# A change to a kernel

A Trainium2 kernel in raw Bass. Each change is traced through the code before it is run; then its result is given, and at the end why.

## The inputs

From the reference program:

~~~python
D_MODEL = 1024
BATCH = 1
SEQ = 256
DEPTH = 2
MEM_LEN = 256
N_MIXERS = 2
N_LAYERS_A = (DEPTH + 1) // 2
N_LAYERS_B = DEPTH // 2
MEM_HEADS = 4
MEM_HEAD_DIM = 128
MEM_W = MEM_HEADS * MEM_HEAD_DIM
CHUNK = 128
A_WIDTH = D_MODEL
A_GROUPS = 8
A_GROUP_DIM = A_WIDTH // A_GROUPS
MLA_HEADS = 8
Q_LORA = 512
KV_LORA = 256
NOPE_DIM = 128
ROPE_DIM = 64
V_DIM = 128
QK_DIM = NOPE_DIM + ROPE_DIM
ROPE_BASE = 10000.0
Q_BLOCK = 128
N_GROUPS = 4
EXPERTS_PER_GROUP = 8
N_EXPERTS = N_GROUPS * EXPERTS_PER_GROUP
TOP_K = 2
EXPERT_FF = 256
TOKEN_BLOCK = 2048
EPS = 1e-6
N_A_LAYERS = (DEPTH + 1) // 2
N_B_LAYERS = DEPTH // 2
HEAD_DIM = 64
ATTN_SCALE = HEAD_DIM ** -0.5
A_DILATED = ((128, 1), (512, 4), (2048, 16))
A_N_GROUPS = 3
A_HEADS_PER_GROUP = D_MODEL // HEAD_DIM
A_HEADS = A_N_GROUPS * A_HEADS_PER_GROUP
A_GROUP_WIDTH = A_HEADS_PER_GROUP * HEAD_DIM
A_IN_COLS = A_N_GROUPS * 3 * A_GROUP_WIDTH
B_HEADS = D_MODEL // HEAD_DIM
B_WIDTH = B_HEADS * HEAD_DIM
def setup_inputs(seed=0):
    out = dict(first_inputs(seed))
    for name, value in second_inputs(seed + 1).items():
        if name != "x":
            out[name + "_2"] = value
    return out
def setup_inputs(seed=0):
    import zlib
    import numpy as np
    out = dict(_drawn_inputs(seed))
    spreads = {}
    factors = {'mem_norm_g': 3.932,
     'mem_qn_g': 2.844,
     'mem_kn_g': 4.848,
     'b_q_norm_g': 5.319,
     'b_kv_norm_g': 2.891,
     'b_qn_g': 3.58,
     'b_kn_g': 3.843,
     'moe_b_group': 5.043,
     'moe_b_expert': 4.476,
     'b_ada_2': 2.771,
     'norm_mix_2': 8.0,
     'norm_ffn_2': 3.989,
     'rel_bias_2': 4.653,
     'a_q_norm_2': 8.0,
     'a_k_norm_2': 8.0,
     'b_f_bias_2': 41.877,
     'b_q_norm_2': 8.0,
     'b_k_norm_2': 8.0,
     'router_group_b_2': 8.0,
     'router_expert_b_2': 8.0}
    for name, (base, spread) in spreads.items():
        noise = np.random.default_rng([zlib.crc32(name.encode()), seed]).standard_normal(out[name].shape)
        drawn = base * np.exp(spread * noise) if base else spread * noise
        out[name] = __import__('jax').numpy.asarray(drawn.astype(out[name].dtype))
    for name, factor in factors.items():
        out[name] = (out[name] * factor).astype(out[name].dtype)
    return out
~~~

## The kernel

This version passes the check below. Parts that the changes do not touch are left out, as marked.

~~~python
from contextlib import ExitStack
import numpy as np
import concourse.bass as bass
from concourse import mybir
F32 = mybir.dt.float32
F32R = mybir.dt.float32r
I32 = mybir.dt.int32
BF16 = mybir.dt.bfloat16
ALU = mybir.AluOpType
ACT = mybir.ActivationFunctionType
X = mybir.AxisListType.X
P = 128
T = 256
TT = T // P
D = 1024
KT = D // P
# ... lines 17 to 22 left out
BANK = 512
S2 = 2 * T
WIN = 64
LIMIT = WIN
FIRST_DOWN = 2
class Signal:
    def __init__(self, sem):
        self.sem = sem
        self.base = 0
    def at(self, n):
        return self.sem, self.base + n
    def passed(self, n):
        self.base += n
# ... lines 36 to 71 left out
        self.sem, self.n = sem, 0
# ... lines 73 to 77 left out
    out, at = [], 0
# ... lines 79 to 83 left out
def build(nc, A, out, stop=99):
    ctx = ExitStack()
    with ctx:
        def sem(name):
            return ctx.enter_context(nc.semaphore(name))
        names = {}
        def sig(name):
            if name not in names:
                names[name] = Signal(sem(name))
            return names[name]
        uniq = [0]
        def sbuf(stack, name, shape, dt=F32):
            uniq[0] += 1
            return stack.enter_context(nc.sbuf_tensor(f"{name}_{uniq[0]}", shape, dt))
# ... lines 98 to 104 left out
        PS = ctx.enter_context(nc.psum_tensor("PS", [P, 8, BANK], F32))
# ... lines 106 to 108 left out
        def weight(name, k, widths):
            first = len(stream.chunks)
# ... lines 111 to 122 left out
        def weight_amid(name, k, widths, ada, ada_last=0):
            first = len(stream.chunks)
# ... lines 125 to 131 left out
        def experts(name, n, aside=0):
            first = len(stream.chunks)
# ... lines 134 to 142 left out
        c_bout = weight_amid("b_w_out", 12, [512] * 2, [1, 1])
        c_moe1 = experts("moe1", 32, FIRST_DOWN)
# ... lines 145 to 152 left out
        catT = sbuf(ctx, "catT", [P, 12, T])
# ... lines 154 to 163 left out
        ada_out = sbuf(ctx, "ada_out", [P, 96])
# ... lines 165 to 167 left out
        before = sbuf(ctx, "before", [P, P], BF16)
# ... lines 169 to 217 left out
        def col(name, n=1, off=0):
            a = col_at[name] + off
            return cols[:, a:a + n]
# ... lines 221 to 255 left out
        def rms_rows(src, xn, junk):
            def on_act(act):
                for t in range(TT):
                    alink(nc.scalar.activation(junk[:], src[:, t, :], ACT.Square, accum_out=stat[:, 0, t:t + 1]))
                nc.scalar.copy(stat[:, 0, 2:4], stat[:, 0, 0:2]).then_inc(sq_ready.sem, 1)
# ... lines 261 to 273 left out
        def keep_busy(bank, n):
            for _ in range(n):
                nc.tensor.matmul(PS[:, bank, :], zero[:, 0:P], zero[:], start=True, stop=True)
        def norm_to_T(src, gain, shift, dst, keep=None, normed=False):
# ... lines 278 to 316 left out
            xt_ready.passed(4)
        def ada_part(dve, c, part, give_back=True):
            dve.wait_ge(*stream.landed(ada_at[c]))
            w = stream.view(ada_at[c], 8)
            dlink(nc.vector.tensor_scalar(part, w[:, 0, :], silu_c[:, 0:1], None, ALU.mult))
            for k in range(1, KT):
                dlink(nc.vector.scalar_tensor_tensor(part, w[:, k, :], silu_c[:, k:k + 1], part, ALU.mult, ALU.add))
            if give_back:
                nc.vector.sem_inc(chunk_used, 1)
        def modulation(l, n, halves):
            lo, hi = n
            dlink(nc.vector.tensor_tensor(mod[:, l, lo:hi], ada_out[:, 48 * l + lo:48 * l + hi], col("b_ada_2", hi - lo, 48 * l + lo), ALU.add))
            for w in halves:
                at, name = ((8, "norm_mix_2"), (32, "norm_ffn_2"))[w]
                nc.vector.scalar_tensor_tensor(mod_gain[:, l, w, :], mod[:, l, at:at + 8], 1.0, col(name, 8, 8 * l), ALU.add, ALU.mult)
        def ada_sums(n, part, first=0):
            for i in range(first, n):
# ... lines 334 to 346 stand in the diff
                pieces.append([(o, min(cut, w - o)) for o in range(0, w, cut)])
            rows_ready, rows_taken, gate_made = sig("rows_ready"), sig("rows_taken"), sig("gate_made")
            units = []
            base = 0
            for c, w in enumerate(widths):
                for t in range(TT):
                    for o, n in pieces[c]:
                        units.append((c, t, o, n, base))
                base += w
            with nc.Block() as block:
                @block.sync
                def _(sp):
                    if aside:
                        aside["sync"](sp)
                    if router is not None:
                        wr, br = router_weights(router)
                        nc.sync.dma_start(wr, A[f"wr{router}"]).then_inc(r_loaded.sem, 16)
                        nc.sync.dma_start(br, A[f"br{router}"].partition_broadcast(P)).then_inc(r_loaded.sem, 16)
                    stream.issue(nc, sp, first + len(widths) + n_ada)
                    if aside:
                        sp.wait_ge(*bias_stored.at(16))
                @block.tensor
                def _(pe):
                    if aside:
                        aside["tensor"](pe)
                    if gate is not None:
                        for j in range(KT):
                            last = nc.tensor.matmul(PS[:, 6 + j // 4, (j % 4) * P:(j % 4 + 1) * P],
                                                    gate[:, j:j + 1].to_broadcast([P, P]), ident[:], start=True, stop=True)
                        last.then_inc(gate_made.sem, 1)
# ... lines 377 to 383 stand in the diff
                        for j in range(k):
# ... lines 385 to 392 stand in the diff
                        eng.sem_inc(chunk_used, 1)
                @block.scalar
                def _(act):
                    if router is not None:
                        nc.scalar.activation(stat[:, 2, 30:31], ones_f[:, 0:1], ACT.Sqrt)
                    for i, (c, t, o, n, b) in enumerate(units):
                        if i % 2 == 0 or evac.only == "act":
                            if evac.only != "dve":
                                act.wait_ge(*rows_ready.at(i + 1))
                                if not (evac.only and sum(ada)):
                                    free_chunk(nc.scalar, i)
                                if i % 2 and evac.only:
                                    act.wait_ge(*rows_taken.at(i))
                                evac(nc.scalar, b + o, n, t, PS[:, i % 8, 0:n]).then_inc(rows_taken.sem, 1)
                    if aside:
                        aside["scalar"](act)
                @block.vector
                def _(dve):
                    done = 0
                    if gate is not None:
                        dve.wait_ge(*gate_made.at(1))
                        dlink(nc.vector.tensor_copy(grow[:], PS[:, 6:8, :].rearrange("p b n -> p (b n)")))
                    if aside:
                        aside["vector"](dve)
                    for i, (c, t, o, n, b) in enumerate(units):
                        if i == 0 or units[i - 1][0] != c:
                            for _ in range(ada[c]):
                                ada_part(dve, ada0 + done, part[:, done, :])
                                done += 1
                                nc.vector.sem_inc(part_ready.sem, 1)
                            if ada_last:
                                ada_part(dve, ada0 + done, part[:, done, :], False)
                                done += 1
                                nc.vector.sem_inc(part_ready.sem, 1)
                        if i % 2 == 1 or evac.only == "dve":
                            if evac.only != "act":
                                dve.wait_ge(*rows_ready.at(i + 1))
                                free_chunk(nc.vector, i)
                                evac(nc.vector, b + o, n, t, PS[:, i % 8, 0:n]).then_inc(rows_taken.sem, 1)
                            elif sum(ada):
                                dve.wait_ge(*rows_ready.at(i + 1))
# ... lines 434 to 447 stand in the diff
        def copy_to(rows):
            def evac(eng, c, n, t, ps):
                if eng is nc.scalar:
                    return nc.scalar.copy(rows[:, t, c:c + n], ps)
                return nc.vector.tensor_copy(rows[:, t, c:c + n], ps)
            evac.only = None
            return evac
        def head_rms(z, groups, hd, rows_scaled=True):
            with ExitStack() as st:
# ... lines 457 to 474 left out
        def project_heads(srcT, first, jobs, aside=None):
            turns = [i for i, job in enumerate(jobs) if job["hd"]]
            with ExitStack() as st:
# ... lines 478 to 494 left out
                def _(pe):
# ... lines 496 to 506 left out
                    for i in range(len(jobs)):
                        pe.wait_ge(*stream.landed(first + i))
# ... lines 509 to 530 left out
                    return nc.vector.tensor_scalar(dst, ps, job["gain"], None, ALU.mult)
# ... lines 532 to 586 left out
        def project_heads_split(srcT, first, jobs, splits=3, rows=None, norm=None, side=None, load_last=None):
            turns = [i for i, job in enumerate(jobs) if job["hd"]]
            with ExitStack() as st:
# ... lines 590 to 617 left out
                def _(pool):
                    for k in range(KT):
                        pool.wait_ge(*(h_odd if k % 2 else h_even).at(k // 2 + 1))
                        nc.gpsimd.tensor_tensor(hs[:, 1, k, :], srcT[:, k, :], hs[:, 0, k, :].bitcast(F32), ALU.subtract).then_inc(h_low.sem, 1)
# ... lines 622 to 669 left out
                    return nc.vector.tensor_scalar(dst, ps, job["gain"], None, ALU.mult)
                @block.scalar
                def _(act):
                    def high(i, ks):
# ... lines 674 to 678 left out
                        for k in ks:
                            if i or k >= splits:
                                act.wait_ge(*w_used.at(KT * i + k - splits + 1))
                            nc.scalar.copy(wk[:, (KT * i + k) % splits, 0, :], w[:, k, :]).then_inc(w_high.sem, 1)
# ... lines 683 to 685 left out
                    for k in range(0, KT, 2):
# ... lines 687 to 689 left out
                        nc.scalar.copy(hs[:, 0, k, :], srcT[:, k, :]).then_inc(h_even.sem, 1)
# ... lines 691 to 719 left out
                def _(dve):
# ... lines 721 to 736 left out
                    for k in range(0, KT, 2):
# ... lines 738 to 741 left out
                        nc.vector.tensor_copy(hs[:, 0, k + 1, :], srcT[:, k + 1, :]).then_inc(h_odd.sem, 1)
# ... lines 743 to 817 left out
        def attention(heads, causal, key_bias=None, key_loaded=None, row_scale=None):
# ... lines 819 to 825 left out
            with ExitStack() as st:
# ... lines 827 to 919 left out
                def _(act):
                    for i in range(n + 2):
                        if i >= 2:
# ... lines 923 to 926 left out
                            nc.scalar.copy(pT[:, j % 2], PS[:, 4:6, 0:NB]).then_inc(pT_ready.sem, 1)
# ... lines 928 to 942 left out
        def dilated_attention(heads, bias, bias_load):
            n = len(heads) // 2
            with ExitStack() as st:
# ... lines 946 to 1063 left out
                def _(act):
# ... lines 1065 to 1070 left out
                    def take(i, j):
                        t, y, kt = PIECES[j]
                        act.wait_ge(*pT_moved.at(6 * i + j + 1))
                        nc.scalar.copy(pT[t][:, y, kt].rearrange("p s q -> p (s q)"), PS[:, 6 + j % 2, 0:3 * P]).then_inc(pT_ready.sem, 1)
# ... lines 1075 to 1085 left out
            for t in range(TT):
                for s, k in ((scores_ready, (n, 2 * n)[t]), (logits_ready, 2 * n), (exp_ready, n), (probs_ready, n)):
                    s[t].passed(k)
            for s, k in ((pT_moved, 6 * n), (pT_ready, 6 * n), (out_ready, n), (out_taken, n)):
                s.passed(k)
            for b in bias_loaded:
                b.passed(3 * 16 * n)
        def add_rows(gate):
            def evac(eng, c, n, t, ps):
                r = x[:, t, c:c + n]
                if gate is not None:
                    dlink(nc.vector.tensor_tensor(ps, ps, gate[:, c:c + n], ALU.mult))
# ... lines 1098 to 1111 stand in the diff
                slot_of = spare[:, 2 * S2:2 * S2 + E]
                xf = spare[:, 2 * S2 + 32:2 * S2 + 32 + 2 * KT * WIN].rearrange("p (b k s) -> p b k s", b=2, k=KT)
                xn_split = sbuf(st, "xn_split", [P, 2, TT, D], F32R)
                gather = sbuf(st, "gather", [P, TT, S2], F32R)
# ... lines 1116 to 1128 left out
                hs = sbuf(st, "hidden_cols", [P, 2, 2, WIN])
                tmp = picked = sbuf(st, "picked", [P, S2])
                weighed = sbuf(st, "weighed", [P, S2])
                back = sbuf(st, "back", [P, 2, T], F32R)
                slot_w = sbuf(st, "slot_w", [P, 2, 1])
                aside = FIRST_DOWN if m < 2 else 0
                first_down = sbuf(st, "first_down", [P, aside, PIECE]) if aside else None
                down_loaded = sig("first_down_loaded")
# ... lines 1137 to 1157 left out
                ct_ready, ct_sb, c_stored = sig("combT_ready"), sig("combT_taken"), sig("comb_stored")
# ... lines 1159 to 1163 left out
                y_high, y_low, combined, y_ready = sig("y_high"), sig("y_low"), sig("y_combined"), sig("y_ready")
                x_added, out_stored = sig("x_added"), sig("out_stored")
# ... lines 1166 to 1172 left out
                def down_weights(e):
                    w = first_down[:, e, :] if e < aside else stream.raw(piece(e, 2))
                    return w.rearrange("p (k f) -> p k f", k=2)
                def down_landed(e):
                    return down_loaded.at(16 * aside) if e < aside else stream.landed(piece(e, 2))
                def fits(eng):
                    return eng.value_load(table[0:1, 32:33], min_val=0, max_val=1)
                def window_of(eng, e):
                    return eng.value_load(table[0:1, e:e + 1], min_val=0, max_val=S2)
                @block.sync
                def _(sp):
                    stream.issue(nc, sp, first)
                    for e in range(aside):
                        nc.sync.dma_start(first_down[:, e, :], A[f"moe{m}"][e][:, 2 * PIECE:3 * PIECE]).then_inc(down_loaded.sem, 16)
                    stream.issue(nc, sp, first + 3 * E - aside)
                    if then == "store":
                        for t in range(TT):
                            sp.wait_ge(*x_added.at(t + 1))
                            nc.sync.dma_start(out[:, t, :], x[:, t, :]).then_inc(out_stored.sem, 16)
# ... lines 1192 to 1197 stand in the diff
                        for e in range(E):
                            start = window_of(nc.gpsimd, e)
                            if e == 0:
# ... lines 1201 to 1205 left out
                            nc.gpsimd.tensor_copy(xf[:, e % 2], xsT[:, :, bass.ds(start, WIN)]).then_inc(win_ready.sem, 1)
                        for j in range(4):
                            nc.gpsimd.sem_inc(cb_loaded[j].sem, 16 * (E // 4))
                        nc.gpsimd.sem_inc(c_stored.sem, 16)
                    with nc.gpsimd.Else():
                        pool.wait_ge(*ct_sb.at(1))
                        nc.gpsimd.dma_start(A["comb_dram"][0:E, :], combT).then_inc(c_stored.sem, 16)
                        pool.wait_ge(*c_stored.at(16))
# ... lines 1214 to 1219 left out
                def _(pe):
# ... lines 1221 to 1227 left out
                    if shift is not None:
                        for k in range(KT):
                            last = nc.tensor.matmul(PS[:, 5, 0:C], shift[:, k:k + 1].to_broadcast([P, P]), wr[:, k, 0:C], start=k == 0, stop=k == KT - 1)
# ... lines 1231 to 1237 left out
                    last.then_inc(r_ready.sem, 1)
                    if gate is not None:
                        for k in range(KT):
# ... lines 1241 to 1247 stand in the diff
                    nc.tensor.matmul(PS[:, 5, 32:32 + E], before[:], picks[:, 1, :], start=False, stop=True)
                    nc.tensor.matmul(PS[:, 5, 64:64 + E], ones_b[:], picks[:, 0, :], start=True, stop=False)
                    nc.tensor.matmul(PS[:, 5, 64:64 + E], ones_b[:], picks[:, 1, :], start=False, stop=True).then_inc(rank_ready.sem, 1)
                    keep_busy(3, 12)
                    def gathered(k, t):
                        for h in range(2):
                            last = nc.tensor.matmul(PS[:, XB[k % 6], :], xn_split[:, h, t, k * P:(k + 1) * P], gather[:, t, :],
                                                    start=t == 0 and h == 0, stop=t == TT - 1 and h == 1)
                        if t == TT - 1:
# ... lines 1257 to 1262 stand in the diff
                        for k in range(6):
                            gathered(k, t)
                    pe.wait_ge(*rank_made.at(1))
# ... lines 1266 to 1294 left out
                    def down_all(e):
# ... lines 1296 to 1304 left out
                        last.then_inc(chunk_used, 2 if e < aside else 3)
# ... lines 1306 to 1349 left out
                    with nc.tensor.If(fits(nc.tensor) > 0):
# ... lines 1351 to 1368 left out
                        nc.tensor.sem_inc(ct_ready.sem, 1)
                        pe.wait_ge(*combined.at(E))
                        nc.tensor.sem_inc(y_ready.sem, 1)
                    with nc.tensor.Else():
# ... lines 1373 to 1383 left out
                        last.then_inc(ct_ready.sem, 1)
# ... lines 1385 to 1387 left out
                        pe.wait_ge(*ct_sb.at(1))
# ... lines 1389 to 1398 left out
                        nc.tensor.sem_inc(y_ready.sem, 1)
                @block.scalar
                def _(act):
# ... lines 1402 to 1405 left out
                    nc.scalar.activation(stat[:, 2, 0:TT], stat[:, 1, 0:TT], ACT.Sqrt).then_inc(rt_ready.sem, 1)
                    act.wait_ge(*rs_ready.at(1))
                    for t in range(TT):
                        nc.scalar.activation(xn_split[:, 0, t], x[:, t, :], ACT.Copy, scale=rs[:, t:t + 1]).then_inc(xn_high.sem, 1)
# ... lines 1410 to 1415 stand in the diff
                    nc.scalar.activation(sc[:, 5, :], sc[:, 4, :], ACT.Exp).then_inc(exp_out.sem, 1)
                    for k in range(0, KT, 2):
                        act.wait_ge(*xs_ready.at(k + 1))
                        nc.scalar.activation(xsT[:, k, 0:S2], PS[:, XB[k % 6], :], ACT.Identity, scale=gain[:, k:k + 1],
                                             bias=shift[:, k:k + 1] if shift is not None else 0.0).then_inc(xs_taken_act.sem, 1)
                        if k == 4:
                            act.wait_ge(*rank_rows.at(1))
                            nc.scalar.copy(ranks, PS[:, 4, :]).then_inc(rank_rows_taken.sem, 1)
                    act.wait_ge(*weight_rows.at(1))
                    nc.scalar.copy(weights, PS[:, 5, :]).then_inc(weight_rows_taken.sem, 1)
                    act.wait_ge(*table_ready.at(1))
                    with nc.scalar.If(fits(nc.scalar) > 0):
                        def high(e):
                            act.wait_ge(*down_ready.at(e + 1))
                            if e >= aside:
# ... lines 1431 to 1435 left out
                        nc.scalar.sem_inc(ct_sb.sem, 1)
# ... lines 1437 to 1446 left out
                    with nc.scalar.Else():
                        act.wait_ge(*ct_ready.at(1))
                        nc.scalar.copy(combT, PS[0:E, 4, 0:T]).then_inc(ct_sb.sem, 1)
# ... lines 1450 to 1455 left out
                    if then == "norm":
                        nc.scalar.activation(stat[:, 2, 30:31], ones_f[:, 0:1], ACT.Sqrt)
                        for t in range(TT):
                            act.wait_ge(*x_added.at(t + 1))
# ... lines 1460 to 1464 left out
                def _(dve):
# ... lines 1466 to 1476 left out
                    def take_xt(b):
                        dve.wait_ge(*xt_ready.at(b + 1))
                        nc.vector.tensor_tensor(hT[:, 2 * b:2 * b + 2, :], PS[:, b, :].rearrange("p (k t) -> p k t", k=2),
                                                gain[:, 2 * b:2 * b + 2].unsqueeze(2).to_broadcast([P, 2, T]), ALU.mult).then_inc(xt_taken.sem, 1)
# ... lines 1481 to 1528 left out
                    dlink(nc.vector.scalar_tensor_tensor(slot_of, tot[:, 1, 0:E], col("lane_next"), w2[:, 0, 0:E], ALU.add, ALU.mult))
# ... lines 1530 to 1539 left out
                    for k in range(1, KT, 2):
                        dve.wait_ge(*xs_ready.at(k + 1))
                        if shift is None:
                            nc.vector.tensor_scalar(xsT[:, k, 0:S2], PS[:, XB[k % 6], :], gain[:, k:k + 1], None, ALU.mult).then_inc(xs_taken_dve.sem, 1)
                        else:
                            nc.vector.tensor_scalar(xsT[:, k, 0:S2], PS[:, XB[k % 6], :], gain[:, k:k + 1], shift[:, k:k + 1],
                                                    ALU.mult, ALU.add).then_inc(xs_taken_dve.sem, 1)
                    dve.wait_ge(*weight_made.at(1))
                    dlink(nc.vector.tensor_tensor(w1[:, :, 0:E], oh1[:, :, 0:E], b(sc[:, 3, :], E), ALU.mult))
                    dlink(nc.vector.tensor_tensor(w2[:, :, 0:E], oh2[:, :, 0:E], b(sc[:, 6, :], E), ALU.mult))
                    nc.vector.tensor_tensor(comb[:], w1[:, :, 0:E], w2[:, :, 0:E], ALU.add).then_inc(c_ready.sem, 1)
                    dve.wait_ge(*table_ready.at(1))
                    with nc.vector.If(fits(nc.vector) > 0):
                        def hidden(e):
                            dve.wait_ge(*silu_ready.at(e + 1))
                            nc.vector.tensor_tensor(hr[:, e % 2, 1, :], PS[:, 4 + e % 2, P:2 * P], hr[:, e % 2, 0, :], ALU.mult).then_inc(hid_ready.sem, 1)
                        def take_turned(e):
                            dve.wait_ge(*turned.at(e + 1))
# ... lines 1558 to 1589 left out
                    with nc.vector.Else():
                        dve.wait_ge(*rs_rows.at(1))
                        for k in range(KT):
                            nc.vector.tensor_tensor(hT[:, k, :], hT[:, k, :], PS[:, 6, 0:T], ALU.mult).then_inc(h_scaled.sem, 1)
                            dve.wait_ge(*h_scaled.at(k + 1))
                            nc.vector.tensor_scalar(hT[:, k, :], hT[:, k, :], shift[:, k:k + 1] if shift is not None else 0.0, None, ALU.add).then_inc(h_shifted.sem, 1)
                        for e in range(E):
# ... lines 1597 to 1603 left out
                            if e >= 2:
                                dve.wait_ge(chunk_used, first + 3 * (e - 1) - min(aside, e - 1))
                            nc.vector.tensor_tensor(hid[:, e % 2, :, :].rearrange("p f t -> p (f t)"), up[:, e % 2, :], sg[:, e % 2, :],
                                                    ALU.mult).then_inc(hid_ready.sem, 1)
                        dve.wait_ge(chunk_used, first + 3 * E - aside)
# ... lines 1609 to 1613 left out
                    dve.wait_ge(*y_ready.at(1))
                    if gate is not None:
                        for t in range(TT):
                            ps = PS[:, 2 * t:2 * t + 2, :].rearrange("p b n -> p (b n)")
                            dlink(nc.vector.tensor_tensor(ps, ps, grow[:], ALU.mult))
                            nc.vector.tensor_tensor(x[:, t, :], x[:, t, :], ps, ALU.add).then_inc(x_added.sem, 1)
                    else:
                        for t in range(TT):
                            ps = PS[:, 2 * t:2 * t + 2, :].rearrange("p b n -> p (b n)")
                            nc.vector.tensor_tensor(x[:, t, :], x[:, t, :], ps, ALU.add).then_inc(x_added.sem, 1)
                    if then == "norm":
# ... lines 1625 to 1627 left out
                        for t in range(TT):
                            dve.wait_ge(*x_added.at(t + 1))
                            nc.vector.tensor_scalar(x_normed[:, t, :], x[:, t, :], rs[:, t:t + 1], None, ALU.mult)
                for s in (gate_ready, up_ready, silu_ready, hid_ready, up_taken, win_ready, half_ready, z_ready, turned, turn_taken,
                          down_ready, picked_ready, back_ready, slot_w_ready, y_high, y_low, combined):
                    s.passed(E)
                norms = 2 if then == "norm" else 1
                for s, k in ((xt_ready, 4), (xt_taken, 4), (shift_row, shift is not None), (sq_ready, norms * TT), (ms_ready, norms), (rt_ready, norms),
                             (rs_ready, 1), (xn_high, TT), (xn_low, TT), (gate_made, gate is not None), (gate_taken, gate is not None),
# ... lines 1637 to 1643 stand in the diff
        ang_ready, t_made, t_done = sig("ang_ready"), sig("bias_made"), sig("bias_done")
        def table_on_pe(pe):
            nc.tensor.matmul(PS[0:48, 7, 0:384], tab[:], oh[:], start=True, stop=True).then_inc(t_made.sem, 1)
        def table_on_dve(dve):
# ... lines 1648 to 1682 left out
        def memory_keys():
            with ExitStack() as st:
# ... lines 1685 to 1739 left out
                def _(act):
# ... lines 1741 to 1747 left out
                    gain = col("mem_norm_g", 8)
                    for b in range(2):
                        act.wait_ge(*turned.at(b + 1))
                        for k in (2 * b, 2 * b + 1):
                            nc.scalar.activation(hT[:, k, :], PS[:, b, (k % 2) * T:(k % 2 + 1) * T], ACT.Copy, scale=gain[:, k:k + 1]).then_inc(taken_act.sem, 1)
# ... lines 1753 to 1775 left out
                    nc.scalar.copy(mkT[:, 0:2, :].rearrange("p h t -> p (h t)"), PS[:, 0, :]).then_inc(taken_act.sem, 1)
# ... lines 1777 to 1779 left out
                    gain = col("norm1_g", 8, 0)
# ... lines 1781 to 1785 left out
                def _(dve):
# ... lines 1787 to 1791 left out
                    gain = col("mem_norm_g", 8)
                    for b in range(2, 4):
                        dve.wait_ge(*turned.at(b + 1))
                        for k in (2 * b, 2 * b + 1):
                            nc.vector.tensor_scalar(hT[:, k, :], PS[:, b, (k % 2) * T:(k % 2 + 1) * T], gain[:, k:k + 1], None, ALU.mult).then_inc(taken_dve.sem, 1)
# ... lines 1797 to 1810 left out
                    gain = col("norm1_g", 8, 0)
# ... lines 1812 to 1821 left out
        class MemoryPart:
# ... lines 1823 to 1836 left out
            def passed(self):
                for s in (self.q_ready, self.q_taken, self.squared, self.scores_ready, self.bias_ready, self.exp_ready, self.probs_ready,
                          self.turned, self.pT_ready, self.out_ready, self.out_taken):
                    s.passed(2)
                for s in (self.sums_ready, self.mean_ready, self.root_ready, self.factor_ready):
                    s.passed(1)
# ... lines 1843 to 1899 left out
            def act_turned(self, act, i):
                act.wait_ge(*self.turned.at(i + 1))
                nc.scalar.copy(self.pT[:, i], self.banks(i)).then_inc(self.pT_ready.sem, 1)
# ... lines 1903 to 1936 left out
        if stop >= 1:
            with ExitStack() as st:
                v = sbuf(st, "v", [P, TT, D])
                uT = sbuf(st, "uT", [P, KT, T])
                part = sbuf(st, "ada_part", [P, 3, 768])
# ... lines 1942 to 1944 left out
                part_ready, ada_made, ada_taken = sig("ada_part_ready"), sig("ada_made"), sig("ada_taken")
# ... lines 1946 to 1964 left out
                def _(pe):
                    def gate(i):
# ... lines 1967 to 1985 left out
                    pe.wait_ge(*part_ready.at(1))
                    ada_sums(3, part).then_inc(ada_made.sem, 1)
# ... lines 1988 to 1991 left out
                    pe.wait_ge(*ada_taken.at(1))
# ... lines 1993 to 2008 left out
                    pe.wait_ge(*part_ready.at(2))
                    ada_sums(2, part).then_inc(ada_made.sem, 1)
                    for i in range(4):
# ... lines 2012 to 2016 left out
                        if i == 1:
                            pe.wait_ge(*ada_taken.at(2))
# ... lines 2019 to 2024 left out
                    pe.wait_ge(*part_ready.at(3))
                    pe.wait_ge(*o_taken.at(2))
                    ada_sums(1, part[:, 2:3]).then_inc(ada_made.sem, 1)
                @block.scalar
                def _(act):
                    def gate(i):
# ... lines 2031 to 2033 left out
                    for c in range(2):
                        for t in range(TT):
                            act.wait_ge(*v_ready.at(2 * c + t + 1))
                            nc.scalar.activation(v[:, t, c * BANK:(c + 1) * BANK], PS[:, 2 * c + t, :], ACT.Gelu).then_inc(v_taken.sem, 1)
# ... lines 2038 to 2056 left out
                def _(dve):
                    def ada(c):
# ... lines 2059 to 2074 left out
                    nc.vector.sem_inc(part_ready.sem, 1)
# ... lines 2076 to 2079 left out
                    dve.wait_ge(*ada_made.at(1))
                    nc.vector.tensor_copy(ada_out[:, 0:18], PS[:, 7, 0:18]).then_inc(ada_taken.sem, 1)
# ... lines 2082 to 2099 left out
                    nc.vector.sem_inc(part_ready.sem, 1)
# ... lines 2101 to 2106 left out
                    for b in range(4):
# ... lines 2108 to 2110 left out
                        nc.vector.tensor_tensor(catT[:, 2 * b:2 * b + 2, :], catT[:, 2 * b:2 * b + 2, :], uT[:, 2 * b:2 * b + 2, :], ALU.mult).then_inc(mixed.sem, 1)
                    dve.wait_ge(*ada_made.at(2))
                    nc.vector.tensor_copy(ada_out[:, 18:30], PS[:, 7, 0:12]).then_inc(ada_taken.sem, 1)
                    ada(5)
                    used()
                    nc.vector.sem_inc(part_ready.sem, 1)
# ... lines 2117 to 2123 left out
                    dve.wait_ge(*ada_made.at(3))
# ... lines 2125 to 2132 left out
        if stop >= 3:
            norm_to_T(x, col("norm1_g", 8, 8), None, hT, x_normed, True)
            with ExitStack() as st:
# ... lines 2136 to 2142 left out
                with ExitStack() as s2:
# ... lines 2144 to 2149 left out
                    part = kn[:].rearrange("p t h d -> p (t h d)")[:, 0:1536].rearrange("p (i n) -> p i n", i=2)
# ... lines 2151 to 2157 left out
                    part_ready, ada_made = sig("ada_part_ready"), sig("ada_made")
# ... lines 2159 to 2176 left out
                    def _(pe):
# ... lines 2178 to 2187 left out
                        pe.wait_ge(*part_ready.at(1))
                        ada_sums(2, part).then_inc(ada_made.sem, 1)
# ... lines 2190 to 2256 left out
                    def _(act):
# ... lines 2258 to 2262 left out
                        def take_q(t):
                            for o in range(3):
                                n = Q + 3 * t + o
                                act.wait_ge(*unit_ready.at(n + 1))
                                nc.scalar.copy(q[:, t].rearrange("p h d -> p (h d)")[:, o * BANK:(o + 1) * BANK], bank(n)).then_inc(taken_act.sem, 1)
# ... lines 2268 to 2270 left out
                        for n in range(Z, ZT):
# ... lines 2272 to 2274 left out
                            nc.scalar.copy(z[:, t, 512 * c:512 * c + w], bank(n)[:, 0:w]).then_inc(taken_act.sem, 1)
# ... lines 2276 to 2307 left out
                        for n in range(QN, 33):
                            if by_act[n]:
# ... lines 2310 to 2312 left out
                                else:
                                    nc.scalar.copy(columns_of(n), bank(n)).then_inc(taken_act.sem, 1)
                    @block.vector
                    def _(dve):
# ... lines 2317 to 2342 left out
                        nc.vector.sem_inc(part_ready.sem, 1)
# ... lines 2344 to 2359 left out
                        dve.wait_ge(*ada_made.at(1))
# ... lines 2361 to 2406 left out
                    memory.passed()
                    for s, k in ((part_ready, 1), (ada_made, 1), (z_stat, 1), (z_mean, 1), (z_root, 1), (z_normed, 1), (k_squared, TT), (stat_ready, TT),
                                 (roots_ready, 3), (q_roped, TT), (k_normed, 2 * TT), (unit_ready, 33), (taken_act, sum(by_act)), (taken_dve, 33 - sum(by_act))):
                        s.passed(k)
                def mla_head(h):
                    lo = (h % 2) * 64
                    return {"pieces": [(qT[:, h, :], kT[:, h, :]), (qrT[lo:lo + 64, h // 2, :], krT[lo:lo + 64, h // 2, :])], "dv": P,
# ... lines 2414 to 2422 stand in the diff
            grow = sbuf(second, "grow", [P, D])
        if stop >= 6:
            with ExitStack() as st:
                for half in range(2):
                    with ExitStack() as s2:
# ... lines 2428 to 2431 left out
                        for g in range(3):
                            jobs += [{"hd": 64, "gain": qk_gain[:, 0:1], "dst": qT[:, g]}, {"hd": 64, "gain": None, "dst": kT[:, g]}]
# ... lines 2434 to 2437 left out
                        bias = [(first_bias[:, 0], first_bias[:, 1]), (other_bias, catT[:, 5:8, :])]
# ... lines 2439 to 2447 left out
                        project_heads_split(hT, c_ain2 + half * 9, jobs, rows=z_rows, load_last=load_two_biases,
                                            norm=(mod_gain[:, 0, 0, :], mod[:, 0, 0:8]) if half == 0 else None)
# ... lines 2450 to 2458 left out
        if stop >= 8:
            with ExitStack() as st:
# ... lines 2461 to 2471 left out
                class ForgetSums:
# ... lines 2473 to 2476 left out
                    def passed(self):
                        for s, k in ((self.made, 1), (self.magnitude, 1), (self.log, 1), (self.sums, 1), (self.stored, 16)):
                            s.passed(k)
# ... lines 2480 to 2498 left out
                    def vector_last(self, dve):
# ... lines 2500 to 2503 left out
                        nc.vector.tensor_tensor_scan(f[:, 3, :], f[:, 1, :], f[:, 2, :], 0.0, ALU.mult, ALU.add).then_inc(self.sums.sem, 1)
                    def sync(self, sp):
                        sp.wait_ge(*self.sums.at(1))
# ... lines 2507 to 2512 left out
                project_heads_split(hT, c_bin2, jobs, rows=catT[:, 0:8, :].rearrange("p (q t k) n -> p q t (k n)", q=2, t=TT),
                                    norm=(mod_gain[:, 1, 0, :], mod[:, 1, 0:8]), side=forget)
# ... lines 2515 to 2525 left out
def kernel(**inputs):
# ... lines 2527 to 2530 left out
    def columns(w, k, widths):
        parts, at = [], 0
# ... lines 2533 to 2562 left out
        E = wg.shape[0]
# ... lines 2564 to 2588 left out
    col_at, at = {}, 0
    for name, part in col_parts:
# ... lines 2591 to 2616 left out
~~~

## The check

Each version is built for the chip and then run in the instruction-level simulator with its race detector on. The run must end, and the outputs must be finite and agree with the reference within bounds. A version can fail by a data race, a semaphore race, a deadlock, NaN or inf, wrong values, a read of memory that it has not written, or a refusal by the build. The simulator fills memory that was never written with NaN and refuses most reads of bytes that still belong to an earlier tile.

## Change 1, to the kernel above

~~~diff
--- before.py
+++ after.py
@@ -334,13 +334,13 @@
                 for m in range(6):
                     last = nc.tensor.matmul(PS[:, 7, 6 * i + m:6 * i + m + 1], part[:, i, m * P:(m + 1) * P], ones_f[:, 0:1], start=True, stop=True)
             return last
-        def project_rows(srcT, k, first, widths, evac, cut=BANK, ada=None, after=None, aside=None, router=None, gate=None, ada_last=0):
+        def project_rows(srcT, k, first, widths, evac, cut=BANK, ada=None, after=None, aside=None, router=None, gate=None, ada_last=0, sums_later=None):
             ctx_rows = ExitStack()
             ada = ada or [0] * len(widths)
             place = [first + c + sum(ada[:c + 1]) for c in range(len(widths))]
             ada0 = sum(at < first for at in ada_at)
             n_ada = sum(ada) + ada_last
-            part = sbuf(ctx_rows, "ada_part", [P, n_ada, 768]) if n_ada else None
+            part = sbuf(ctx_rows, "ada_part", [P, n_ada, 768]) if sums_later is None else sums_later
             part_ready, ada_made = sig("ada_part_ready"), sig("ada_made")
             pieces = []
             for c, w in enumerate(widths):
@@ -377,7 +377,7 @@
                     for i, (c, t, o, n, _) in enumerate(units):
                         if i == 0 or units[i - 1][0] != c:
                             pe.wait_ge(*stream.landed(place[c]))
-                        if i + 1 == len(units) and n_ada > 1:
+                        if i + 1 == len(units) and n_ada > 1 and sums_later is None:
                             pe.wait_ge(*part_ready.at(n_ada - 1))
                             ada_sums(n_ada - 1, part)
                         w = stream.view(place[c], k)
@@ -385,8 +385,9 @@
                             last = nc.tensor.matmul(PS[:, i % 8, 0:n], srcT[:, j, t * P:(t + 1) * P], w[:, j, o:o + n],
                                                     start=j == 0, stop=j == k - 1)
                         last.then_inc(rows_ready.sem, 1)
-                    pe.wait_ge(*part_ready.at(n_ada))
-                    ada_sums(n_ada, part, n_ada - 1).then_inc(ada_made.sem, 1)
+                    if sums_later is None:
+                        pe.wait_ge(*part_ready.at(n_ada))
+                        ada_sums(n_ada, part, n_ada - 1).then_inc(ada_made.sem, 1)
                     keep_busy(4, 4 if gate is None else 8)
                 def free_chunk(eng, i):
                     if i + 1 == len(units) or units[i + 1][0] != units[i][0]:
@@ -434,14 +435,14 @@
                                 free_chunk(nc.vector, i)
                     for _ in range(ada_last):
                         nc.vector.sem_inc(chunk_used, 1)
-                    if n_ada:
+                    if sums_later is None:
                         dve.wait_ge(*ada_made.at(1))
                         dlink(nc.vector.tensor_copy(ada_out[:, 6 * ada0:6 * (ada0 + done)], PS[:, 7, 0:6 * done]))
                     if after is not None:
                         after()
             ctx_rows.close()
             part_ready.passed(n_ada)
-            ada_made.passed(1)
+            ada_made.passed(1 if sums_later is None else 0)
             rows_ready.passed(len(units))
             rows_taken.passed(len(units))
             gate_made.passed(1 if gate is not None else 0)
@@ -1098,14 +1099,16 @@
                 return nc.vector.tensor_tensor(r, r, ps, ALU.add)
             evac.only = "dve"
             return evac
-        def moe(m, first, E, gain, shift, gate, then):
+        def moe(m, first, E, gain, shift, gate, then, room=None, sums=0):
             G = 4
             per = E // G
             C = E + G
             XB = (0, 1, 2, 3, 6, 7)
             wr, br = router_weights(m)
             with ExitStack() as st:
-                xsT = sbuf(st, "xsT", [P, KT, S2 + WIN])
+                xsT = sbuf(st, "xsT", [P, KT, S2 + WIN]) if room is None else room
+                part = xsT[:].rearrange("p k s -> p (k s)")[:, 0:sums * 768].rearrange("p (i n) -> p i n", i=sums) if sums else None
+                ada_made, ada_taken = sig("ada_made"), sig("ada_taken")
                 spare = catT[:].rearrange("p k t -> p (k t)")
                 weights = spare[:, 0:S2]
                 ranks = spare[:, S2:2 * S2]
@@ -1192,6 +1195,8 @@
                         sp.wait_ge(*out_stored.at(16 * TT))
                 @block.gpsimd
                 def _(pool):
+                    if sums:
+                        pool.wait_ge(*ada_made.at(1))
                     nc.gpsimd.memset(xsT[:, :, S2:S2 + WIN], 0.0).then_inc(tail_zeroed.sem, 1)
                     pool.wait_ge(*table_ready.at(1))
                     with nc.gpsimd.If(fits(nc.gpsimd) > 0):
@@ -1241,7 +1246,9 @@
                             last = nc.tensor.matmul(PS[:, 6 + k // 4, (k % 4) * P:(k % 4 + 1) * P],
                                                     gate[:, k:k + 1].to_broadcast([P, P]), ident[:], start=True, stop=True)
                         last.then_inc(gate_made.sem, 1)
-                    keep_busy(3, 18 if gate is None else 10)
+                    if sums:
+                        ada_sums(sums, part).then_inc(ada_made.sem, 1)
+                    keep_busy(3, 10 if gate is not None or sums else 18)
                     pe.wait_ge(*picks_ready.at(1))
                     nc.tensor.matmul(PS[:, 5, 0:E], before[:], picks[:, 0, :], start=True, stop=True)
                     nc.tensor.matmul(PS[:, 5, 32:32 + E], ones_b[:], picks[:, 0, :], start=True, stop=False)
@@ -1257,6 +1264,8 @@
                             last.then_inc(xs_ready.sem, 1)
                     if gate is not None:
                         pe.wait_ge(*gate_taken.at(1))
+                    if sums:
+                        pe.wait_ge(*ada_taken.at(1))
                     for t in range(TT):
                         pe.wait_ge(*xn_low.at(t + 1))
                         pe.wait_ge(*gather_ready.at(t + 1))
@@ -1410,6 +1419,9 @@
                     if gate is not None:
                         act.wait_ge(*gate_made.at(1))
                         nc.scalar.copy(grow[:], PS[:, 6:8, :].rearrange("p b n -> p (b n)")).then_inc(gate_taken.sem, 1)
+                    if sums:
+                        act.wait_ge(*ada_made.at(1))
+                        nc.scalar.copy(ada_out[:, 48:48 + 6 * sums], PS[:, 7, 0:6 * sums]).then_inc(ada_taken.sem, 1)
                     act.wait_ge(*exp_in.at(1))
                     nc.scalar.activation(w1[:, :, 0:G], w1[:, :, 0:G], ACT.Exp).then_inc(exp_out.sem, 1)
                     act.wait_ge(*exp_in.at(2))
@@ -1637,7 +1649,7 @@
                              (r_ready, 1), (c_ready, 1), (rank_made, 1), (rank_rows, 1), (exp_in, 2), (exp_out, 2), (picks_ready, 1),
                              (rank_ready, 1), (gather_ready, TT), (xs_ready, KT), (xs_taken_act, KT // 2), (xs_taken_dve, KT // 2),
                              (weight_made, 1), (weight_rows, 1), (weight_rows_taken, 1), (rank_rows_taken, 1), (table_ready, 1), (tail_zeroed, 1), (rs_rows, 1), (h_scaled, KT), (h_shifted, KT),
-                             (ct_ready, 1), (ct_sb, 1), (c_stored, 16), (y_ready, 1), (x_added, TT), (down_loaded, 16 * aside), (out_stored, 16 * TT if then == "store" else 0)):
+                             (ct_ready, 1), (ct_sb, 1), (c_stored, 16), (y_ready, 1), (x_added, TT), (ada_made, sums > 0), (ada_taken, sums > 0), (down_loaded, 16 * aside), (out_stored, 16 * TT if then == "store" else 0)):
                     s.passed(int(k))
                 for s in cb_loaded:
                     s.passed(16 * (E // 4))
@@ -2414,9 +2426,11 @@
                             "v": lambda kt: vv[:, kt, h, :],
                             "out": catT[:, h:h + 2, :].rearrange("p h t -> p (h t)") if h % 2 == 0 else None}
                 attention([mla_head(h) for h in range(8)], True, row_scale=qs[:, 2])
-            project_rows(catT, 12, c_bout, [512] * 2, add_rows(None), ada=[1, 1], after=lambda: modulation(0, (0, 48), (0, 1)), router=1)
-        if stop >= 4:
-            moe(1, c_moe1, 32, col("norm2_g", 8, 8), None, None, "norm")
+            with ExitStack() as st:
+                columns_room = sbuf(st, "xsT", [P, KT, S2 + WIN])
+                parts = columns_room[:].rearrange("p k s -> p (k s)")[:, 0:2 * 768].rearrange("p (i n) -> p i n", i=2)
+                project_rows(catT, 12, c_bout, [512] * 2, add_rows(None), ada=[1, 1], after=lambda: modulation(0, (0, 48), (0, 1)), router=1, sums_later=parts)
+                moe(1, c_moe1, 32, col("norm2_g", 8, 8), None, None, "norm", room=columns_room, sums=2)
         first_block.close()
         if stop >= 5:
             second = ExitStack()
~~~

### Trace

1. Hunks in order.
- `project_rows` gains `sums_later`; when it is given, `part` is that view, otherwise an sbuf tile.
- PE's early `ada_sums(n_ada - 1, part)` and its last `part_ready` wait and sums are skipped when `sums_later` is given.
- DVE's `ada_made` wait and the copy of PS bank 7 to `ada_out` are skipped likewise; `ada_made.passed` becomes 0.
- `moe` gains `room` and `sums`: `xsT` may be `room`, `part` is its first 1536 floats, and signals `ada_made`, `ada_taken` are taken.
- Pool waits on `ada_made` before the tail memset.
- PE runs `ada_sums(2, part)` into bank 7 and shortens `keep_busy`; later it waits on `ada_taken`.
- ACT copies bank 7 to `ada_out[:, 48:60]`; the `passed` list grows.
- The caller allocates `columns_room` and calls both functions.

2. Does `part` break calls without `sums_later`? The old guard was `if n_ada else None`; it is now unconditional. The old PE code ran `ada_sums(n_ada, part, n_ada - 1)` in every call. With `n_ada` 0 that is `range(-1, 0)`, which indexes `None`, so the passing kernel made no call with 0. All remaining calls have at least one piece and behave as before.

3. Which columns? Stage 1 fills `ada_out[:, 0:18]` and `18:30`, and one further piece through `ada_made.at(3)`: pieces 0 to 5. The MLA stage sums two more, 6 and 7. So `ada0` should be 8, and the removed copy wrote `ada_out[:, 48:60]`. The new one writes `48:48 + 6 * 2`, the same range. `after` is `modulation(0, (0, 48), (0, 1))`, which reads `ada_out[:, 0:48]` only. It therefore loses nothing by the copy coming later. Layer 1 values are wanted by a `modulation(1, ...)` after this `moe`; the printed uses in stage 6 (`mod[:, 0, 0:8]`) are layer 0.

4. `project_rows` by hand: widths 512 twice and two tokens tiles give 4 units, banks 0 to 3. DVE at unit 0 runs `ada_part(…, part[:, 0, :])`, increments `part_ready`, then takes units 0 and 1. At unit 2 it makes part 1, then takes units 2 and 3. Increments of `part_ready` total 2 and `passed(n_ada)` is 2. Nobody waits on them now. `chunk_used` increments come from DVE (`give_back` and `free_chunk`), which depend on landed chunks and `rows_ready`, not on the removed PE waits. PE's remaining waits are the landed chunks, so no cycle arises.

5. PE reads `part` in `moe` with no `part_ready` wait. Is the DVE write ordered before it? The two functions use separate blocks. `x`, written by DVE in `add_rows` in the first block, is read by ACT at `nc.scalar.activation(xn_split[:, 0, t], x[:, t, :], …)` in the second, and semaphore bases are advanced between blocks. A cross-block read with no covering wait before it would need the block's end to join the engines, though this one comes after `act.wait_ge(*rs_ready.at(1))`. The last link of each `ada_part` is also followed on DVE by increments, the evacuations and a long `modulation`. The definition of `dlink` is left out. On this reading the parts are finished before PE starts `moe`.

6. Bytes of the view: `xsT` rows are 8 × 576 = 4608 floats; two parts take 1536, i.e. k=0, k=1 and 384 columns of k=2. Who overwrites them, and when?
- Pool's memset of columns 512:576 hits k=0 and 1. It follows `pool.wait_ge(*ada_made.at(1))`, attached to the last sums matmul.
- ACT writes k=0 after `xs_ready.at(1)`, and has itself passed `ada_made.at(1)`.
- DVE writes k=1 after `xs_ready.at(2)`, incremented by a matmul issued after the sums. The Trainium skill states that MATMULs start and complete in program order, so the sums' reads are over. PE also passed `ada_taken` first.
Some aliases in `moe` stand in left-out lines, so whether any of them lies in `xsT` early cannot be seen.

7. Bank 7 in `moe`. The previous block left it idle: units use 0 to 3 and `keep_busy` bank 4. With a gate, the same spot of PE's code fills banks 6 and 7, so the spot suits bank 7; here the gate is None. `ada_sums` writes columns 0 to 11, each a single `start=True, stop=True` matmul. The page on PSUM says `first_mm` clears bits, not data, so column 0 survives the following eleven. ACT reads columns 0:12 after `ada_made`, while PE goes on in banks 3 and 5. The next bank 7 write is `gathered(5, 0)`, XB[5] = 7, behind `pe.wait_ge(*ada_taken.at(1))`. No collision.

8. Deadlock? PE reaches the sums after the router matmuls, which precede ACT's new copy just as they precede the gate copy. ACT waits for `ada_made` after `xn_high`, before `exp_in`. PE after the sums waits `picks_ready`, which may need `exp_out`; ACT gets there once the sums are done. Pool's memset now starts later, but the sums need nothing from Pool in the printed lines. The chain is acyclic.

9. Semaphore bases. `ada_made`: project_rows makes 0 increments and passes 0; `moe` makes 1 and passes `sums > 0`, 1. Other `moe` calls pass 0. `ada_taken` was used only in stage 1, with two printed increments and waits at 1 and 2. Was it passed there? Lines 2125 to 2132 are left out. If its base stayed 0, PE's new wait would be met early. No printed line shows `ada_taken` left unadvanced, so no fault can be rested on this.

10. Space: `columns_room` is 18432 bytes, replacing 6144 of parts during `project_rows`; growth is 12288 in a phase lacking the large `moe` tiles (`xn_split` alone 16384). During `moe` the same `xsT` is counted once. Operands: part slices are [P, 128] FP32 in SBUF, ACT reads PSUM and writes SBUF, and Pool touches SBUF only. All are legal.

11. Weighing: no fault follows from the printed lines. The riskiest new access is reusing the `xsT` bytes as `part`, closed by `pool.wait_ge(*ada_made.at(1))` and by PE order for `xs_ready`. Bank 7 is closed by the `ada_taken` wait. What remains open is the unseen `ada_taken` base and unseen aliases. The forecast is that it passes.

Verdict before the run: it passes the check (chance of passing: 83 in 100).

### Result

The version passed the check.

## Why change 1 passed

A near version read memory that it had not written, or went out of bounds:

~~~text
RuntimeError: Attempt to read data for sbuf tensor ada_out_15 (id: 20) accessed memory that's partially uninitialized
~~~

From that version to this one:

~~~diff
--- before.py
+++ after.py
@@ -1422,5 +1422,5 @@
                     if sums:
                         act.wait_ge(*ada_made.at(1))
-                        nc.scalar.copy(ada_out[:, 48 - 6 * sums:48], PS[:, 7, 0:6 * sums]).then_inc(ada_taken.sem, 1)
+                        nc.scalar.copy(ada_out[:, 48:48 + 6 * sums], PS[:, 7, 0:6 * sums]).then_inc(ada_taken.sem, 1)
                     act.wait_ge(*exp_in.at(1))
                     nc.scalar.activation(w1[:, :, 0:G], w1[:, :, 0:G], ACT.Exp).then_inc(exp_out.sem, 1)
@@ -1561,7 +1561,4 @@
                     dlink(nc.vector.tensor_tensor(w2[:, :, 0:E], oh2[:, :, 0:E], b(sc[:, 6, :], E), ALU.mult))
                     nc.vector.tensor_tensor(comb[:], w1[:, :, 0:E], w2[:, :, 0:E], ALU.add).then_inc(c_ready.sem, 1)
-                    if sums:
-                        dve.wait_ge(*ada_taken.at(1))
-                        modulation(0, (0, 48), (0, 1))
                     dve.wait_ge(*table_ready.at(1))
                     with nc.vector.If(fits(nc.vector) > 0):
@@ -2433,5 +2430,5 @@
                 columns_room = sbuf(st, "xsT", [P, KT, S2 + WIN])
                 parts = columns_room[:].rearrange("p k s -> p (k s)")[:, 0:2 * 768].rearrange("p (i n) -> p i n", i=2)
-                project_rows(catT, 12, c_bout, [512] * 2, add_rows(None), ada=[1, 1], router=1, sums_later=parts)
+                project_rows(catT, 12, c_bout, [512] * 2, add_rows(None), ada=[1, 1], after=lambda: modulation(0, (0, 48), (0, 1)), router=1, sums_later=parts)
                 moe(1, c_moe1, 32, col("norm2_g", 8, 8), None, None, "norm", room=columns_room, sums=2)
         first_block.close()
~~~

The easiest place to break was the destination of the deferred sums. The removed copy wrote `ada_out[:, 6 * ada0:6 * (ada0 + done)]`. Six pieces from the first stage and two from the MLA stage make `ada0` 8, so its range was 48 to 60. The new copy in `moe` has that number by hand: `ada_out[:, 48:48 + 6 * sums]`, again 48 to 60.

The near version wrote `48 - 6 * sums:48`, columns 36 to 48. The simulator then refused a read of `ada_out` as partially uninitialized. The reader is likely a later layer 1 `modulation`, whose call is not printed. `modulation(0, (0, 48), (0, 1))` reads only columns 0 to 48, and this version passes with that call run before the new copy, so those columns were already written. The rule comes from the message and the code: each column read needs a writer.

Two other risks close in the code. The parts share the bytes of `xsT`: Pool's memset waits `ada_made.at(1)`, ACT waits it before its `xsT` writes, and DVE waits `xs_ready`, signalled by matmuls issued later. The Trainium skill's TensorE page has matmuls complete in program order. In bank 7, `pe.wait_ge(*ada_taken.at(1))` holds `gathered` back until the copy is done.

The trace in hindsight. Step 3 decided it: recounted, pieces 0 to 5 plus 6 and 7 give `ada0` 8 and columns 48 to 60, exactly where the near version went wrong. Steps 6 and 7 rightly close the reuse of `xsT` and of bank 7; step 6 names the writers of k=0 and k=1 but not ACT's write of k=2, which the same `ada_made` wait covers.

Step 5 rested on `dlink`, whose definition is left out, and on the join between blocks. Step 9 left the base of `ada_taken` open, and step 6 left unseen aliases open. The pass, with the race detector on, shows no fault from these in the simulator; it settles nothing about the chip.

To carry over. When a copy out of PSUM moves to another function and its computed column range becomes a constant, recompute that range from the pieces made before it, and check that every column a later call reads still has a writer.
